# A change to a kernel

A Trainium2 kernel in Tile for eight cores. Each change is traced through the code before it is run; then its result is given, and at the end why.

## The inputs

From the reference program:

~~~python
D_MODEL = 1024
BATCH = 1
SEQ = 512
DEPTH = 1
ROPE_THETA = 10000.0
NORM_EPS = 1e-6
GN_EPS = 1e-5
RET_HEADS = 4
RET_DK = 64
RET_DV = 128
RET_CHUNK = 128
NSA_HEADS = 8
NSA_KV_HEADS = 2
NSA_DK = 64
NSA_GROUP = NSA_HEADS // NSA_KV_HEADS
CMP_BLOCK = 32
CMP_STRIDE = 16
CMP_HID = 256
SLC_BLOCK = 64
SLC_TOPK = 16
SLC_LOCAL = 2
WINDOW = 512
NSA_QBLOCK = 128
SEL_BIG = 1e9
NEG = -1e30
D_RET = RET_HEADS * RET_DV
D_NSA = NSA_HEADS * NSA_DK
D_MIX = D_RET + D_NSA
RET_QK = RET_HEADS * RET_DK
NSA_KV = NSA_KV_HEADS * NSA_DK
NSA_GATES = 3 * NSA_HEADS
SPLITS = [RET_QK, RET_QK, D_RET, D_RET, D_NSA] + [NSA_KV] * 6 + [NSA_GATES]
IN_COLS = sum(SPLITS)
D_FF = 2816
CONV_WIDTH = 3
kernel_name = 'hybrid_retention_nsa_convffn_sandwich'
_drawn_inputs = setup_float32
def setup_float32(seed: int = 0) -> dict:
    key = jax.random.key(0)
    ks = jax.random.split(key, 20)
    L = DEPTH
    def nrm(k, shape, scale):
        return jax.random.normal(k, shape, jnp.float32) * scale
    def gain(k, shape):
        return 1.0 + 0.02 * jax.random.normal(k, shape, jnp.float32)
    return {
        'x': nrm(ks[0], (BATCH, SEQ, D_MODEL), 1.0),
        'norm_mix_pre': gain(ks[1], (L, D_MODEL)),
        'w_in': nrm(ks[2], (L, D_MODEL, IN_COLS), D_MODEL ** -0.5),
        'ret_gn_w': gain(ks[3], (L, D_RET)),
        'cmp_k_pos': nrm(ks[4], (L, CMP_BLOCK, NSA_DK), 0.02),
        'cmp_k_w1': nrm(ks[5], (L, CMP_BLOCK * NSA_DK, CMP_HID), (CMP_BLOCK * NSA_DK) ** -0.5),
        'cmp_k_w2': nrm(ks[6], (L, CMP_HID, NSA_DK), CMP_HID ** -0.5),
        'cmp_v_pos': nrm(ks[7], (L, CMP_BLOCK, NSA_DK), 0.02),
        'cmp_v_w1': nrm(ks[8], (L, CMP_BLOCK * NSA_DK, CMP_HID), (CMP_BLOCK * NSA_DK) ** -0.5),
        'cmp_v_w2': nrm(ks[9], (L, CMP_HID, NSA_DK), CMP_HID ** -0.5),
        'w_out': nrm(ks[10], (L, D_MIX, D_MODEL), D_MIX ** -0.5),
        'norm_mix_post': gain(ks[11], (L, D_MODEL)),
        'norm_ffn_pre': gain(ks[12], (L, D_MODEL)),
        'ffn_w_up': nrm(ks[13], (L, D_MODEL, 2 * D_FF), D_MODEL ** -0.5),
        'ffn_conv': nrm(ks[14], (L, CONV_WIDTH, 2 * D_FF), CONV_WIDTH ** -0.5),
        'ffn_w_down': nrm(ks[15], (L, D_FF, D_MODEL), D_FF ** -0.5),
        'norm_ffn_post': gain(ks[16], (L, D_MODEL)),
    }
def setup_float32(seed=0):
    import zlib
    import numpy as np
    out = dict(_drawn_inputs(seed))
    spreads = {}
    factors = {'ret_gn_w': 3.929,
     'cmp_k_pos': 64.0,
     'cmp_v_pos': 6.579,
     'norm_mix_post': 3.439,
     'norm_ffn_pre': 3.483,
     'norm_ffn_post': 17.482}
    for name, (base, spread) in spreads.items():
        noise = np.random.default_rng([zlib.crc32(name.encode()), seed]).standard_normal(out[name].shape)
        drawn = base * np.exp(spread * noise) if base else spread * noise
        out[name] = __import__('jax').numpy.asarray(drawn.astype(out[name].dtype))
    for name, factor in factors.items():
        out[name] = (out[name] * factor).astype(out[name].dtype)
    return out
def setup_inputs():
    return {k: jnp.asarray(v).astype(jnp.bfloat16) for k, v in setup_float32(0).items()}
~~~

## The kernel

This version passes the check below. Parts that the changes do not touch are left out, as marked.

~~~python
import numpy as np
import ml_dtypes
import concourse.bass as bass
from concourse import mybir
BF = mybir.dt.bfloat16
F32 = mybir.dt.float32
AF = mybir.ActivationFunctionType
ALU = mybir.AluOpType
AX = mybir.AxisListType
GROUPS = [list(range(8))]
EPS = 1e-6
GN_EPS = 1e-5
# ... lines 13 to 25 left out
def _tables():
# ... lines 27 to 30 left out
    cs = np.stack([np.cos(ang), np.sin(ang)], 1)
    ret = np.zeros((4, 128, 2, 512))
    for h in range(4):
        lg = np.log(1.0 - 2.0 ** (-5.0 - h))
        f = np.exp(lg * (t - 256.0))
        ret[h, :64] = cs[:64] * f
        ret[h, 64:] = cs[64:] / f * 0.125
# ... lines 38 to 47 left out
    r2 = np.zeros((128, 128))
    r2[:64, :64] = rot
    r2[64:, 64:] = rot
    c["r2"] = r2
    idup = np.zeros((128, 128))
    idup[:64, :64] = np.eye(64)
    idup[:64, 64:] = np.eye(64)
    c["idup"] = idup
    rdup = np.zeros((128, 128))
    rdup[:64, :64] = rot
    rdup[:64, 64:] = rot
    c["rdup"] = rdup
# ... lines 60 to 63 left out
    c["mc"] = np.where(ok > 0, 0.0, NEG).reshape(128, 128)
    c["ok"] = ok.reshape(128, 128)
    ce = 16 * n + 31
    ca = inv[p % 32][:, None] * ce[None, :]
    c["ccos"] = np.cos(ca)
    c["csin"] = np.sin(ca)
# ... lines 70 to 74 left out
    return _bf(np.concatenate([c[k] for k in names], 1)), offs, _bf(cs.reshape(128, 1024)), _bf(ret.reshape(4, 128, 1024))
def kernel(tc, ins, outs):
    from concourse.masks import make_identity
    nc = tc.nc
    V, S, T, G = nc.vector, nc.scalar, nc.tensor, nc.gpsimd
    const_np, offs, cs_np, ret_np = _tables()
    const_d = nc.inline_tensor(const_np, name="tconst")
    cs_d = nc.inline_tensor(cs_np, name="tcs")
    ret_d = nc.inline_tensor(ret_np, name="tret")
    x = ins["x"][0]
    w_in = ins["w_in"][0].rearrange("(k p) c -> p k c", p=128)
    w_out = ins["w_out"][0]
    w_up = ins["ffn_w_up"][0].rearrange("(k p) c -> p k c", p=128)
    w_dn = ins["ffn_w_down"][0]
    out = outs[0][0]
    with (
        tc.sbuf_pool(name="sb", bufs=1) as sb,
        tc.sbuf_pool(name="wk", bufs=2) as wk,
        tc.tile_pool(name="ps", bufs=1, space=bass.MemoryType.PSUM) as ps,
    ):
        def mm(dt=F32, shape=(128, 512)):
            return ps.tile(list(shape), dt, name="mm", tag="mm", bufs=4)
        def tpb(shape=(128, 1024)):
            return ps.tile(list(shape), BF, name="tp", tag="tp", bufs=2)
        def ob(shape=(128, 512)):
            return ps.tile(list(shape), F32, name="ob", tag="ob", bufs=2)
        x_sb = sb.tile([128, 4, 1024], BF, name="x_sb", tag="x8")
        for i in range(4):
            nc.sync.dma_start(out=x_sb[:, i], in_=x[128 * i:128 * (i + 1), :])
        nw = sb.tile([8, 128], BF, name="nw")
        S.dma_start(out=nw[:], in_=ins["norm_mix_pre"][0].rearrange("(k p) -> k p", p=128))
        posw = sb.tile([8, 128], BF, name="posw")
        S.dma_start(out=posw[:, 0:64], in_=ins["cmp_k_pos"][0])
        S.dma_start(out=posw[:, 64:128], in_=ins["cmp_v_pos"][0])
        zt = sb.tile([128, 512], BF, name="zt")
        V.memset(zt[:], 0.0)
# ... lines 111 to 117 stand in the diff
            return cst[0:rows, o:o + n]
        pid = nc.sync.partition_id()
        g = pid // 4
        b = (pid // 2) % 2
        p = pid % 2
        rh = pid // 2
# ... lines 124 to 126 left out
        wkk = sb.tile([128, 8, 64], BF, name="wkk")
        wr = sb.tile([128, 8, 128], BF, name="wr")
        wc = sb.tile([128, 8, 128], BF, name="wc")
        wt = sb.tile([128, 8, 195], BF, name="wt")
        wg = sb.tile([128, 8, 24], BF, name="wg")
        def wload(dst, off, n=64):
# ... lines 133 to 147 stand in the diff
        nc.sync.dma_start(
            out=rcs[:], in_=ret_d[bass.ds(rh, 1), :, :].rearrange("o p (a t) -> p (o a) t", a=2)
# ... lines 150 to 156 stand in the diff
        nc.sync.dma_start(out=w2[:, 1], in_=ins["cmp_v_w2"][0].rearrange("(m p) c -> p m c", p=128))
# ... lines 158 to 185 stand in the diff
        nwT = sb.tile([128, 8], F32, name="nwT")
        V.tensor_copy(nwT[:], nwp[:, 0:8])
# ... lines 188 to 243 stand in the diff
        V.tensor_tensor(
            out=blk[:].rearrange("p l n -> p n l"),
# ... lines 246 to 253 stand in the diff
            for l in range(8):
                T.matmul(hk[:, 31 * m:31 * m + 31], w1[0:64, l, 128 * m:128 * m + 128], blk[0:64, l, :],
                         start=(l == 0), stop=(l == 7))
                T.matmul(hv[:, 31 * m:31 * m + 31], w1[64:128, l, 128 * m:128 * m + 128], blk[64:128, l, :],
                         start=(l == 0), stop=(l == 7))
        hpart = sb.tile([128, 124], BF, name="hpart")
        S.copy(hpart[:, 0:62], hk[:, 0:62])
        S.copy(hpart[:, 62:124], hv[:, 0:62])
        hall = sb.tile([128, 8, 124], BF, name="hall")
        with tc.collective(replica_groups=GROUPS, shared_outs=[hall[:]], sems=1) as cc:
# ... lines 264 to 284 stand in the diff
            pw = pt[:, 0:390].rearrange("p (i c) -> p i c", i=2)
            for ii in range(2):
                i = 2 * h + ii
# ... lines 288 to 299 stand in the diff
        negm = sb.tile([128, 4, 2], F32, name="negm")
        rsum = sb.tile([128, 4, 2], F32, name="rsum")
        pbs = {}
        def scores(i):
            L = 128 * (i + 1)
            pb = sb.tile([128, 2, L], BF, name=f"pb{i}")
            pbs[i] = pb
            if i == 0:
                scs = [mm(), mm()]
                for h in range(2):
                    T.matmul(scs[h][:, 0:384], ident[:], C("m01"), start=True, stop=False, skip_group_check=True)
                for ii, o in ((0, 0), (1, 128)):
                    for h in range(2):
                        hs = slice(64 * h, 64 * h + 64)
                        T.matmul(scs[h][:, o:o + 128 * ii + 128], qT[hs, 128 * ii:128 * ii + 128], kT[hs, 0:128 * ii + 128],
                                 start=False, stop=True, skip_group_check=True)
                views = [scs[h][:, 0:128] for h in range(2)]
                pbs["v1"] = [scs[h][:, 128:384] for h in range(2)]
            elif i == 1:
                views = pbs["v1"]
            else:
                scs = [mm(), mm()]
                for h in range(2):
                    hs = slice(64 * h, 64 * h + 64)
                    T.matmul(scs[h][:, 0:L], qT[hs, 128 * i:L], kT[hs, 0:L], start=True, stop=False, skip_group_check=True)
                for h in range(2):
                    T.matmul(scs[h][:, 128 * i:L], ident[:], C("m1"), start=False, stop=True, skip_group_check=True)
                views = [scs[h][:, 0:L] for h in range(2)]
            for h in range(2):
                V.tensor_reduce(out=negm[:, i, h:h + 1], in_=views[h], axis=AX.X, op=ALU.max, negate=True)
            for h in range(2):
                S.activation(pb[:, h], views[h], AF.Exp, bias=negm[:, i, h:h + 1], accum_out=rsum[:, i, h:h + 1])
        pTs = {}
        def ptrans(i):
            L = 128 * (i + 1)
            tp = tpb()
            tv = tp[:, 0:2 * L].rearrange("p (h k) -> p h k", h=2)
            for h in range(2):
                for j in range(i + 1):
                    T.transpose(tv[:, h, 128 * j:128 * j + 128], pbs[i][:, h, 128 * j:128 * j + 128], ident[:])
            pT = sb.tile([128, 2, L], BF, name=f"pT{i}")
            V.tensor_copy(pT[:], tv)
            pTs[i] = pT
# ... lines 343 to 352 stand in the diff
        T.matmul(pr[:], C("r2"), abr[:, 1], start=False, stop=True)
        rqT = sb.tile([64, 512], BF, name="rqT")
        rkT = sb.tile([64, 512], BF, name="rkT")
        S.copy(rqT[:], pr[0:64, :])
# ... lines 357 to 379 stand in the diff
                T.matmul(oR[:, i], ao[:, aidx[(j, i)]], vR[:, j], start=(j == 0), stop=False)
            T.matmul(oR[:, i], ad[:, i], vR[:, i], start=(i == 0), stop=True)
        st = sb.tile([128, 4, 6], F32, name="st")
        for i in range(4):
            V.bn_stats(out=st[:, i], in_=oR[:, i])
        stall = sb.tile([128, 8, 24], F32, name="stall")
        with tc.collective(replica_groups=GROUPS, shared_outs=[stall[:]], sems=1) as cc:
            (rv_,) = cc.sems
            inc = cc.remote_dma_broadcast_einops(
                stall[:], st[:].rearrange("p i s -> p (i s)"), remote_sem=rv_, repeat="R p f -> S p R f")
            cc.wait_inc(rv_, inc, acquire=[stall[:]])
        hx = sb.tile([128, 4, 31], F32, name="hx")
        g4 = V.snap((pv // 4) * 4)
        V.tensor_reduce(out=hx[:].rearrange("p a n -> p (a n)"), in_=hall[:, bass.ds(g4, 4), :].rearrange("p r c -> p c r"),
                        axis=AX.X, op=ALU.add)
        hu = sb.tile([128, 4, 31], F32, name="hu")
        V.tensor_mul(hu[:], hx[:], hx[:])
        V.tensor_scalar(out=hu[:], in0=hu[:], scalar1=0.044715, scalar2=1.0, op0=ALU.mult, op1=ALU.add)
        V.tensor_mul(hu[:], hu[:], hx[:])
        S.activation(hu[:], hu[:], AF.Tanh, scale=0.7978845608028654)
# ... lines 400 to 433 stand in the diff
        V.tensor_tensor(out=cx[:], in0=pscv, in1=cm[:].unsqueeze(2).to_broadcast([128, 4, 32]), op=ALU.subtract)
        ce = sb.tile([128, 4, 32], BF, name="ce")
# ... lines 436 to 455 stand in the diff
        V.tensor_copy(st2[:].rearrange("p i r s -> p r i s"),
                      stall[:, bass.ds(r2_, 2), :].rearrange("p r (i s) -> p r i s", i=4))
        for i in range(4):
            V.bn_aggr(out=mv[:, i], in_=st2[:, i].rearrange("p r s -> p (r s)"))
# ... lines 460 to 473 stand in the diff
            with tc.collective(replica_groups=GROUPS, shared_outs=[rcv], sems=1) as cc:
                (rv_,) = cc.sems
                inc = cc.remote_dma_broadcast_einops(rcv, snd, remote_sem=rv_, rearrange="R p S f -> S p R f")
                cc.wait_inc(rv_, inc, acquire=[rcv])
        yT = sb.tile([128, 2, 8, 64], BF, name="yT")
        rcvR = sb.tile([128, 8, 64], BF, name="rcvR")
        rcvN = sb.tile([128, 8, 64], BF, name="rcvN")
        tp = tpb((128, 512))
        for i in range(4):
            T.transpose(tp[:, 128 * i:128 * i + 128], y2[:, i].rearrange("p h d -> p (h d)"), ident[:])
        S.activation(yT[:, 1].rearrange("p s t -> p (s t)"), tp[:], AF.Copy, scale=gnf[:])
        a2a(yT[:, 1], rcvR[:])
        coef = sb.tile([128, 4, 2], F32, name="coef")
        V.reciprocal(coef[:], rsum[:])
        V.tensor_mul(coef[:], coef[:], gat[:, :, 0:2])
# ... lines 489 to 492 left out
        bc = lambda c: c.unsqueeze(2).to_broadcast([128, 4, 64])
        V.tensor_mul(y1[:, :, bass.ds(s1, 1), :].rearrange("p i o d -> p i (o d)"), oNv[:, :, 1], bc(coef[:, :, 1]))
        y0 = sb.tile([128, 4, 64], F32, name="y0")
        V.tensor_mul(y0[:], oNv[:, :, 0], bc(coef[:, :, 0]))
        V.tensor_mul(yc[:], oC, bc(csum[:]))
        V.tensor_add(y1[:, :, bass.ds(s0, 1), :].rearrange("p i o d -> p i (o d)"), yc[:], y0[:])
        tp = tpb((128, 512))
        for i in range(4):
            T.transpose(tp[:, 128 * i:128 * i + 128], y1[:, i].rearrange("p h d -> p (h d)"), ident[:])
        V.tensor_copy(yT[:, 0].rearrange("p s t -> p (s t)"), tp[:])
        a2a(yT[:, 0], rcvN[:])
        wo = sb.tile([128, 8, 1024], BF, name="wo")
        G.tensor_copy(wo[0:1, 0:8:4, 0:1], hall[0:1, 0:1, 0:1].to_broadcast([1, 2, 1]))
        for q in range(2):
            nc.sync.dma_start(out=wo[:, 4 * q:4 * q + 4], in_=w_out[512 * q:512 * q + 512, :].rearrange("(k p) c -> p k c", p=128))
        wu = sb.tile([128, 8, 2, 352], BF, name="wu")
        G.tensor_copy(wu[0:1, 0:8:4, :, 0:1], hall[0:1, 0:1, 0:1].unsqueeze(2).to_broadcast([1, 2, 2, 1]))
        for hf in range(2):
            for s in range(2):
                nc.sync.dma_start(
                    out=wu[:, 4 * hf:4 * hf + 4, s],
                    in_=w_up[:, 4 * hf:4 * hf + 4, bass.ds(pid * 352 + 2816 * s, 352)],
                )
        wd = sb.tile([128, 3, 8, 1024], BF, name="wd")
        widths = (128, 128, 96)
        def wdload(j, q):
            n = widths[j]
            nc.sync.dma_start(
                out=wd[0:n, j, 4 * q:4 * q + 4],
                in_=w_dn.rearrange("(r f) c -> f r c", r=8)[128 * j:128 * j + n, 4 * q:4 * q + 4, :],
# ... lines 523 to 557 stand in the diff
        rsumT = sb.tile([128, 4, 64], BF, name="rsumT")
        rr2 = rcvR[:].rearrange("p (k o) t -> p k o t", o=2)
        V.tensor_add(rsumT[:], rr2[:, :, 0], rr2[:, :, 1])
        for k in range(4):
            for hf in range(2):
                T.matmul(res[64 * hf:64 * hf + 64, :], rsumT[:, k], wo[:, k, 512 * hf:512 * hf + 512],
                         start=False, stop=False, skip_group_check=True)
        rn = rcvN[:].rearrange("p (g b q) t -> p g b q t", g=2, b=2)
        V.tensor_add(ysum[:].rearrange("p (g q) t -> p g q t", g=2), rn[:, :, 0], rn[:, :, 1])
        for k in range(4):
# ... lines 568 to 597 stand in the diff
        aT = sb.tile([128, 3, 8, 64], BF, name="aT")
# ... lines 599 to 614 stand in the diff
                                       in1=cv[0:n, 1:512], op0=ALU.mult, op1=ALU.add)
                V.scalar_tensor_tensor(out=cv[0:n, 2:512], in0=pu[0:n, 0:510], scalar=cwT[0:n, q, 0:1],
                                       in1=cv[0:n, 2:512], op0=ALU.mult, op1=ALU.add)
                cs_.append(cv)
            ge = wk.tile([128, 512], F32, name="ge")
            S.activation(ge[0:n], cs_[0][0:n], AF.Gelu_apprx_tanh)
            V.tensor_mul(aT[0:n, j].rearrange("p s t -> p (s t)"), ge[0:n], cs_[1][0:n])
            a2a(aT[0:n, j], rcvF[0:n, j])
        def down(j):
            n = widths[j]
            for R in range(8):
# ... lines 626 to 640 stand in the diff
        with tc.collective(replica_groups=GROUPS, shared_outs=[fa[:]], sems=1) as cc:
            (rv_,) = cc.sems
            inc = cc.remote_dma_broadcast_einops(fa[:], fo[:], remote_sem=rv_, repeat="R p f -> S p R f")
            cc.wait_inc(rv_, inc, acquire=[fa[:]])
        for hf in range(2):
            nc.sync.dma_start(out=out.rearrange("(r t) c -> t r c", t=64)[:, :, 512 * hf:512 * hf + 512],
                              in_=fa[64 * hf:64 * hf + 64])
~~~

## The check

Each version is built for the chip and then run in the instruction-level simulator with its race detector on. The run must end, and the outputs must be finite and agree with the reference within bounds. A version can fail by a data race, a semaphore race, a deadlock, NaN or inf, wrong values, a read of memory that it has not written, or a refusal by the build. The simulator fills memory that was never written with NaN and refuses most reads of bytes that still belong to an earlier tile. Tile gives a tile its slot at its first write; tiles of one tag take their slots in the order in which the code first writes them, while other ready work may be reordered; a deadlock over slots is found when the kernel is built.

## Change 1, to the kernel above

~~~diff
--- before.py
+++ after.py
@@ -111,7 +111,11 @@
         ident = sb.tile([128, 128], BF, name="ident")
         make_identity(nc, ident[:])
         mhalf = sb.tile([128, 4], F32, name="mhalf")
-        G.memset(mhalf[:], -0.5)
+        V.memset(mhalf[:], -0.5)
+        one = sb.tile([128, 128], BF, name="one")
+        V.memset(one[:], 1.0)
+        epst = sb.tile([128, 1], F32, name="epst")
+        V.memset(epst[:], EPS)
         cst = sb.tile([128, const_np.shape[1]], BF, name="cst")
         def C(nm, rows=128):
             o, n = offs[nm]
@@ -133,15 +137,15 @@
             nc.sync.dma_start(out=dst, in_=w_in[:, :, bass.ds(off, n)])
         wload(wc[:, :, 0:64], g * 64 + 2048)
         wload(wc[:, :, 64:128], g * 64 + 2176)
+        wload(wkk[:], b * 256 + g * 64 + 2304)
+        cs = sb.tile([128, 2, 512], BF, name="cs")
+        nc.sync.dma_start(out=cs[:], in_=cs_d[:, :].rearrange("p (a t) -> p a t", a=2))
         wload(wq[:, :, 0:64], h0 * 64 + 1536)
         wload(wq[:, :, 64:128], h1 * 64 + 1536)
-        cs = sb.tile([128, 2, 512], BF, name="cs")
-        nc.sync.dma_start(out=cs[:], in_=cs_d[:, :].rearrange("p (a t) -> p a t", a=2))
         w1 = sb.tile([128, 8, 256], BF, name="w1")
         nc.sync.dma_start(out=w1[0:64], in_=ins["cmp_k_w1"][0].rearrange("(l d) h -> d l h", d=64))
         nc.sync.dma_start(out=w1[64:128], in_=ins["cmp_v_w1"][0].rearrange("(l d) h -> d l h", d=64))
         nc.sync.dma_start(out=cst[:], in_=const_d[:, :])
-        wload(wkk[:], b * 256 + g * 64 + 2304)
         wload(wr[:, :, 0:64], rh * 64)
         wload(wr[:, :, 64:128], rh * 64 + 256)
         rcs = sb.tile([128, 2, 512], BF, name="rcs")
@@ -150,7 +154,7 @@
         )
         wload(wg[:], 2816, 24)
         wload(wt[:, :, 0:64], b * 256 + g * 64 + 2432)
-        wload(wt[:, :, 67:131], pid * 64 + 512)
+        wload(wt[:, :, 64:128], pid * 64 + 512)
         wload(wt[:, :, 131:195], pid * 64 + 1024)
         w2 = sb.tile([128, 2, 2, 64], BF, name="w2")
         nc.sync.dma_start(out=w2[:, 0], in_=ins["cmp_k_w2"][0].rearrange("(m p) c -> p m c", p=128))
@@ -158,28 +162,31 @@
         gn = sb.tile([128, 1], BF, name="gn")
         for hf in range(2):
             nc.sync.dma_start(out=gn[64 * hf:64 * hf + 64], in_=ins["ret_gn_w"][0].rearrange("(p o) -> p o", o=1))
-        cw = sb.tile([3, 2, 352], BF, name="cw")
-        nc.sync.dma_start(out=cw[:, 0], in_=ins["ffn_conv"][0][:, bass.ds(pid * 352, 352)])
-        nc.sync.dma_start(out=cw[:, 1], in_=ins["ffn_conv"][0][:, bass.ds(pid * 352 + 2816, 352)])
+        cw = sb.tile([3, 2, 384], BF, name="cw")
+        G.memset(cw[:], 0.0)
         xo = sb.tile([128, 512], BF, name="xo")
         wb = sb.tile([128, 3, 512], BF, name="wb")
-        for hf in range(2):
-            nc.sync.dma_start(out=xo[64 * hf:64 * hf + 64], in_=x[bass.ds(pid * 64, 64), 512 * hf:512 * hf + 512])
-        for j, nm in enumerate(("norm_mix_post", "norm_ffn_pre", "norm_ffn_post")):
+        def late_loads():
+            nc.sync.dma_start(out=cw[:, 0, 0:352], in_=ins["ffn_conv"][0][:, bass.ds(pid * 352, 352)])
+            nc.sync.dma_start(out=cw[:, 1, 0:352], in_=ins["ffn_conv"][0][:, bass.ds(pid * 352 + 2816, 352)])
             for hf in range(2):
-                nc.sync.dma_start(
-                    out=wb[64 * hf:64 * hf + 64, j],
-                    in_=ins[nm][0:1, 512 * hf:512 * hf + 512].to_broadcast([64, 512]),
-                )
+                nc.sync.dma_start(out=xo[64 * hf:64 * hf + 64], in_=x[bass.ds(pid * 64, 64), 512 * hf:512 * hf + 512])
+                wbv = wb[64 * hf:64 * hf + 64]
+                for j, nm in enumerate(("norm_mix_post", "norm_ffn_pre", "norm_ffn_post")):
+                    nc.sync.dma_start(
+                        out=wbv[:, j], in_=ins[nm][0:1, 512 * hf:512 * hf + 512].to_broadcast([64, 512]),
+                    )
         pg = G.partition_id()
         gg = (pg // 4) * 4 + (pg % 2) * 2
         gb = (pg // 2) % 2
         goffs = [(gb + 1) * 8 + gg + gb, (gb + 1) * 8 + gg + 1 - gb, gg + gb]
         for j, go in enumerate(goffs):
-            G.tensor_copy(wt[:, :, 64 + j:65 + j], wg[:, :, bass.ds(go, 1)])
-        wm = mm()
-        for _ in range(10):
-            T.matmul(wm[:], zt[:, 0:128], zt[:], start=True, stop=True)
+            G.tensor_copy(wt[:, :, 128 + j:129 + j], wg[:, :, bass.ds(go, 1)])
+        def warm(n):
+            wm = mm()
+            for _ in range(n):
+                T.matmul(wm[:], zt[:, 0:128], zt[:], start=True, stop=True)
+        warm(7)
         nwp = tpb((128, 16))
         T.transpose(nwp[:, 0:8], nw[:], ident[0:8, 0:8])
         T.transpose(nwp[:, 8:16], posw[:], ident[0:8, 0:8])
@@ -188,56 +195,67 @@
         posT = sb.tile([128, 8], BF, name="posT")
         V.tensor_copy(posT[:], nwp[:, 8:16])
         ss = sb.tile([128, 4], F32, name="ss")
-        rs = sb.tile([128, 4], F32, name="rs")
-        dg = sb.tile([128, 4, 128], BF, name="dg")
         hT = sb.tile([128, 8, 512], BF, name="hT", tag="h8")
+        def sumsq(i, e):
+            junk = wk.tile([128, 1024], BF, name="junk", tag="cv0")
+            if e is S:
+                S.activation(junk[:], x_sb[:, i], AF.Square, accum_out=ss[:, i:i + 1])
+            else:
+                e.scalar_tensor_tensor(
+                    out=junk[:], in0=x_sb[:, i], scalar=1.0, in1=x_sb[:, i],
+                    op0=ALU.mult, op1=ALU.mult, accum_out=ss[:, i:i + 1],
+                )
+        sumsq(0, S)
+        sumsq(1, V)
         for h in range(2):
-            for i in (2 * h, 2 * h + 1):
-                junk = wk.tile([128, 1024], BF, name="junk")
-                if i % 2 == 0:
-                    S.activation(junk[:], x_sb[:, i], AF.Square, accum_out=ss[:, i:i + 1])
-                else:
-                    V.scalar_tensor_tensor(
-                        out=junk[:], in0=x_sb[:, i], scalar=1.0, in1=x_sb[:, i],
-                        op0=ALU.mult, op1=ALU.mult, accum_out=ss[:, i:i + 1],
-                    )
-                G.tensor_scalar(out=rs[:, i:i + 1], in0=ss[:, i:i + 1], scalar1=1.0 / 1024, scalar2=EPS,
-                                op0=ALU.mult, op1=ALU.add)
-                G.tensor_tensor(out=rs[:, i:i + 1], in0=rs[:, i:i + 1], in1=mhalf[:, 0:1], op=ALU.pow)
-                V.tensor_scalar(out=dg[:, i], in0=ident[:], scalar1=rs[:, i:i + 1], scalar2=None, op0=ALU.mult)
-            for kb in range(4):
-                tp = mm()
-                tv = tp[:].rearrange("p (k t) -> p k t", k=2)
+            for kb in range(2):
+                tp = tpb()
+                tv = tp[:].rearrange("p (k t) -> p k t", k=4)
                 for i in (2 * h, 2 * h + 1):
-                    for k in range(2):
-                        T.matmul(tv[:, k, 128 * (i - 2 * h):128 * (i - 2 * h + 1)],
-                                 x_sb[:, i, 128 * (2 * kb + k):128 * (2 * kb + k + 1)], dg[:, i], start=True, stop=True)
-                for k in range(2):
-                    kk = 2 * kb + k
+                    for k in range(4):
+                        T.transpose(tv[:, k, 128 * (i - 2 * h):128 * (i - 2 * h + 1)],
+                                    x_sb[:, i, 128 * (4 * kb + k):128 * (4 * kb + k + 1)], ident[:])
+                for k in range(4):
+                    kk = 4 * kb + k
                     dst = hT[:, kk, 256 * h:256 * h + 256]
-                    if k == 0:
+                    if k < 2 or (k == 2 and kb == 0):
                         V.tensor_scalar(out=dst, in0=tv[:, k], scalar1=nwT[:, kk:kk + 1], scalar2=None, op0=ALU.mult)
                     else:
                         S.activation(dst, tv[:, k], AF.Copy, scale=nwT[:, kk:kk + 1])
+        sumsq(2, V)
+        sumsq(3, S)
+        rs = sb.tile([128, 4], F32, name="rs")
+        G.tensor_scalar(out=rs[:], in0=ss[:], scalar1=1.0 / 1024, scalar2=EPS, op0=ALU.mult, op1=ALU.add)
+        G.tensor_tensor(out=rs[:], in0=rs[:], in1=mhalf[:], op=ALU.pow)
+        dg = sb.tile([128, 4, 128], BF, name="dg")
+        for i in range(4):
+            V.tensor_scalar(out=dg[:, i], in0=ident[:], scalar1=rs[:, i:i + 1], scalar2=None, op0=ALU.mult)
         def proj(w, n):
             pt = mm()
             for k in range(8):
                 T.matmul(pt[0:n, :], w[:, k, :], hT[:, k, :], start=(k == 0), stop=(k == 7))
             return pt
         def ropeab(pt, n, tab):
-            xb = wk.tile([128, 512], BF, name="xb")
+            xb = wk.tile([128, 512], BF, name="xb", tag="xb")
             S.copy(xb[0:n], pt[0:n, :])
-            ab = wk.tile([128, 2, 512], BF, name="ab")
+            ab = wk.tile([128, 2, 512], BF, name="ab", tag="cv1")
             V.tensor_mul(ab[0:n, 0], xb[0:n], tab[0:n, 0])
             V.tensor_mul(ab[0:n, 1], xb[0:n], tab[0:n, 1])
             return ab
         qT = sb.tile([128, 512], BF, name="qT")
         kT = sb.tile([128, 512], BF, name="kT")
         pt = proj(wc, 128)
+        pk_ = proj(wkk, 64)
+        rp = mm()
+        T.matmul(rp[:], one[:], dg[:].rearrange("p i t -> p (i t)"), start=True, stop=True)
+        rbc = sb.tile([128, 512], BF, name="rbc")
+        S.copy(rbc[:], rp[:])
+        kvc = sb.tile([128, 512], BF, name="kvc")
+        V.tensor_mul(kvc[:], pt[:], rbc[:])
+        csr = sb.tile([128, 2, 512], BF, name="csr")
+        G.tensor_tensor(out=csr[:], in0=cs[:], in1=rbc[:].unsqueeze(1).to_broadcast([128, 2, 512]), op=ALU.mult)
         blk = sb.tile([128, 8, 31], BF, name="blk")
         pv = V.partition_id()
-        kvc = sb.tile([128, 512], BF, name="kvc")
-        V.tensor_copy(kvc[:], pt[:])
         kv16 = kvc[:].rearrange("p (n l) -> p n l", l=16)
         n0 = V.snap((pv // 2) % 2)
         l0 = V.snap((pv % 2) * 8)
@@ -246,8 +264,9 @@
             in0=kv16[:, bass.ds(n0, 31), bass.ds(l0, 8)],
             in1=posT[:].unsqueeze(1).to_broadcast([128, 31, 8]), op=ALU.add,
         )
+        abk = ropeab(pk_, 64, csr)
         pq = proj(wq, 128)
-        abq = ropeab(pq, 128, cs)
+        abq = ropeab(pq, 128, csr)
         hk = mm()
         hv = mm()
         for m in range(2):
@@ -264,21 +283,22 @@
             (rv_,) = cc.sems
             inc = cc.remote_dma_broadcast_einops(hall[:], hpart[:], remote_sem=rv_, repeat="R p f -> S p R f")
             cc.wait_inc(rv_, inc, acquire=[hall[:]])
+        late_loads()
+        rcr = sb.tile([128, 2, 512], BF, name="rcr")
+        G.tensor_tensor(out=rcr[:], in0=rcs[:], in1=rbc[:].unsqueeze(1).to_broadcast([128, 2, 512]), op=ALU.mult)
+        pr = mm()
+        T.matmul(pr[:], C("idup", 64), abk[0:64, 0], start=True, stop=False)
+        T.matmul(pr[:], C("rdup", 64), abk[0:64, 1], start=False, stop=True)
+        S.copy(kT[:], pr[:])
         pr = mm()
         T.matmul(pr[:], ident[:], abq[:, 0], start=True, stop=False)
         T.matmul(pr[:], C("r2"), abq[:, 1], start=False, stop=True)
         S.activation(qT[:], pr[:], AF.Copy, scale=0.125)
-        pk_ = proj(wkk, 64)
-        abk = ropeab(pk_, 64, cs)
-        prr = proj(wr, 128)
-        pr = mm()
-        T.matmul(pr[:], C("idup", 64), abk[0:64, 0], start=True, stop=False)
-        T.matmul(pr[:], C("rdup", 64), abk[0:64, 1], start=False, stop=True)
-        S.copy(kT[:], pr[:])
-        abr = ropeab(prr, 128, rcs)
-        vN = sb.tile([128, 4, 64], BF, name="vN")
-        vR = sb.tile([128, 4, 64], BF, name="vR")
-        gth = sb.tile([128, 4, 3], F32, name="gth")
+        vNR = sb.tile([128, 4, 128], BF, name="vNR")
+        vN = vNR[:, :, 0:64]
+        vR = vNR[:, :, 64:128]
+        gr = sb.tile([128, 4, 67], F32, name="gr")
+        gth = sb.tile([128, 4, 67], F32, name="gth")
         sg = sb.tile([128, 4, 64], BF, name="sg")
         def tokproj(h):
             pt = mm()
@@ -288,12 +308,11 @@
                 for k in range(8):
                     T.matmul(pw[:, ii], hT[:, k, 128 * i:128 * i + 128], wt[:, k, :], start=(k == 0), stop=(k == 7))
             sl = slice(2 * h, 2 * h + 2)
-            V.tensor_copy(vN[:, sl], pw[:, :, 0:64])
-            S.copy(vR[:, sl], pw[:, :, 67:131])
-            S.activation(gth[:, sl], pw[:, :, 64:67], AF.Tanh, scale=0.5)
-            th = wk.tile([128, 2, 64], F32, name="th")
-            S.activation(th[:], pw[:, :, 131:195], AF.Tanh, scale=0.5)
-            V.scalar_tensor_tensor(out=sg[:, sl], in0=th[:], scalar=1.0, in1=pw[:, :, 131:195],
+            rsl = rs[:, sl].unsqueeze(2)
+            V.tensor_mul(gr[:, sl], pw[:, :, 128:195], rsl.to_broadcast([128, 2, 67]))
+            V.tensor_mul(vNR[:, sl], pw[:, :, 0:128], rsl.to_broadcast([128, 2, 128]))
+            S.activation(gth[:, sl], gr[:, sl], AF.Tanh, scale=0.5)
+            V.scalar_tensor_tensor(out=sg[:, sl], in0=gth[:, sl, 3:67], scalar=1.0, in1=gr[:, sl, 3:67],
                                    op0=ALU.add, op1=ALU.mult)
         oN = ob()
         oNv = oN[:].rearrange("p (i h d) -> p i h d", i=4, h=2)
@@ -343,10 +362,15 @@
         def pvmm(i):
             for h in range(2):
                 for j in range(i + 1):
-                    T.matmul(oNv[:, i, h], pTs[i][:, h, 128 * j:128 * j + 128], vN[:, j, :], start=(j == 0), stop=(j == i))
+                    T.matmul(oNv[:, i, h], pTs[i][:, h, 128 * j:128 * j + 128], vN[:, j], start=(j == 0), stop=(j == i))
         oRC = ob()
         oR = oRC[:, 0:256].rearrange("p (i d) -> p i d", i=4)
         oC = oRC[:, 256:512].rearrange("p (i d) -> p i d", i=4)
+        scores(0)
+        scores(1)
+        prr = proj(wr, 128)
+        abr = ropeab(prr, 128, rcr)
+        scores(2)
         tokproj(0)
         pr = mm()
         T.matmul(pr[:], ident[:], abr[:, 0], start=True, stop=False)
@@ -357,23 +381,27 @@
         V.tensor_copy(rkT[:], pr[64:128, :])
         tokproj(1)
         gat = sb.tile([128, 4, 3], F32, name="gat")
-        V.tensor_scalar(out=gat[:], in0=gth[:], scalar1=0.5, scalar2=0.5, op0=ALU.mult, op1=ALU.add)
+        V.tensor_scalar(out=gat[:], in0=gth[:, :, 0:3], scalar1=0.5, scalar2=0.5, op0=ALU.mult, op1=ALU.add)
+        scores(3)
+        ptrans(0)
+        ptrans(1)
         pd = mm()
         for i in range(4):
             T.matmul(pd[:, 128 * i:128 * i + 128], rkT[:, 128 * i:128 * i + 128], rqT[:, 128 * i:128 * i + 128],
                      start=True, stop=True)
         pa = mm()
         T.matmul(pa[:, 0:384], rkT[:, 0:128], rqT[:, 128:512], start=True, stop=True)
-        pc = mm()
-        T.matmul(pc[:, 0:256], rkT[:, 128:256], rqT[:, 256:512], start=True, stop=True)
-        T.matmul(pc[:, 256:384], rkT[:, 256:384], rqT[:, 384:512], start=True, stop=True)
         ad = sb.tile([128, 4, 128], BF, name="ad")
         V.tensor_mul(ad[:], pd[:].rearrange("p (i k) -> p i k", i=4), C("tri").unsqueeze(1).to_broadcast([128, 4, 128]))
         ao = sb.tile([128, 6, 128], BF, name="ao")
         S.copy(ao[:, 0:3], pa[:, 0:384].rearrange("p (i k) -> p i k", i=3))
+        pc = mm()
+        T.matmul(pc[:, 0:256], rkT[:, 128:256], rqT[:, 256:512], start=True, stop=True)
+        T.matmul(pc[:, 256:384], rkT[:, 256:384], rqT[:, 384:512], start=True, stop=True)
         S.copy(ao[:, 3:6], pc[:, 0:384].rearrange("p (i k) -> p i k", i=3))
-        scores(0)
-        scores(1)
+        pvmm(0)
+        pvmm(1)
+        ptrans(2)
         aidx = {(0, 1): 0, (0, 2): 1, (0, 3): 2, (1, 2): 3, (1, 3): 4, (2, 3): 5}
         for i in range(4):
             for j in range(i):
@@ -400,34 +428,29 @@
         hid = sb.tile([128, 4, 32], BF, name="hid")
         V.memset(hid[:], 0.0)
         V.scalar_tensor_tensor(out=hid[:, :, 0:31], in0=hu[:], scalar=1.0, in1=hx[:], op0=ALU.add, op1=ALU.mult)
-        scores(2)
-        ptrans(0)
-        ptrans(1)
-        pk = mm()
+        cb = mm()
+        pk, pv_, pk2 = cb[0:64, 0:32], cb[0:32, 32:96], cb[0:64, 96:128]
+        psc = cb[:, 128:256]
         for m in range(2):
-            T.matmul(pk[0:64, 0:32], w2[:, 0, m, :], hid[:, m, :], start=(m == 0), stop=(m == 1))
+            T.matmul(pk, w2[:, 0, m, :], hid[:, m, :], start=(m == 0), stop=(m == 1))
+        for m in range(2):
+            T.matmul(pv_, hid[:, 2 + m, :], w2[:, 1, m, :], start=(m == 0), stop=(m == 1))
         kab = sb.tile([64, 2, 32], BF, name="kab")
-        V.tensor_mul(kab[:, 0], pk[0:64, 0:32], C("ccos", 64))
-        V.tensor_mul(kab[:, 1], pk[0:64, 0:32], C("csin", 64))
-        pv_ = mm()
-        for m in range(2):
-            T.matmul(pv_[0:32, 0:64], hid[:, 2 + m, :], w2[:, 1, m, :], start=(m == 0), stop=(m == 1))
+        V.tensor_mul(kab[:, 0], pk, C("ccos", 64))
+        V.tensor_mul(kab[:, 1], pk, C("csin", 64))
         vc = sb.tile([32, 64], BF, name="vc")
-        S.activation(vc[:], pv_[0:32, 0:64], AF.Copy, scale=0.5)
-        pvmm(0)
-        pvmm(1)
-        pk2 = mm()
-        T.matmul(pk2[0:64, 0:32], ident[0:64, 0:64], kab[:, 0], start=True, stop=False)
-        T.matmul(pk2[0:64, 0:32], C("r2", 64)[:, 0:64], kab[:, 1], start=False, stop=True)
+        S.activation(vc[:], pv_, AF.Copy, scale=0.5)
+        pvmm(2)
+        ptrans(3)
+        T.matmul(pk2, ident[0:64, 0:64], kab[:, 0], start=True, stop=False)
+        T.matmul(pk2, C("r2", 64)[:, 0:64], kab[:, 1], start=False, stop=True)
         kcT = sb.tile([64, 32], BF, name="kcT")
-        S.activation(kcT[:], pk2[0:64, 0:32], AF.Copy, scale=0.5)
-        scores(3)
-        ptrans(2)
-        psc = mm()
-        pscv = psc[:, 0:128].rearrange("p (i n) -> p i n", i=4)
-        T.matmul(psc[:, 0:128], ident[:], C("mc"), start=True, stop=False, skip_group_check=True)
+        S.activation(kcT[:], pk2, AF.Copy, scale=0.5)
+        pscv = psc.rearrange("p (i n) -> p i n", i=4)
+        T.matmul(psc, ident[:], C("mc"), start=True, stop=False, skip_group_check=True)
         for i in range(4):
             T.matmul(pscv[:, i], qT[0:64, 128 * i:128 * i + 128], kcT[:], start=False, stop=True, skip_group_check=True)
+        pvmm(3)
         cm = sb.tile([128, 4], F32, name="cm")
         V.tensor_reduce(out=cm[:], in_=pscv, axis=AX.X, op=ALU.max)
         cx = sb.tile([128, 4, 32], F32, name="cx")
@@ -436,20 +459,23 @@
         S.activation(ce[:], cx[:], AF.Exp)
         V.tensor_mul(ce[:], ce[:], C("ok").rearrange("p (i n) -> p i n", i=4))
         csum = sb.tile([128, 4], F32, name="csum")
+        tp = tpb((32, 512))
+        for i in range(4):
+            T.transpose(tp[:, 128 * i:128 * i + 128], ce[:, i], ident[:])
+        pcT = sb.tile([32, 512], BF, name="pcT")
+        S.copy(pcT[:], tp[:])
         V.tensor_reduce(out=csum[:], in_=ce[:], axis=AX.X, op=ALU.add)
         V.tensor_scalar(out=csum[:], in0=csum[:], scalar1=1e-30, scalar2=None, op0=ALU.max)
         V.reciprocal(csum[:], csum[:])
         V.tensor_mul(csum[:], csum[:], gat[:, :, 2])
-        pvmm(2)
-        ptrans(3)
-        tp = tpb((32, 512))
-        for i in range(4):
-            T.transpose(tp[:, 128 * i:128 * i + 128], ce[:, i], ident[:])
-        pcT = sb.tile([32, 512], BF, name="pcT")
-        S.copy(pcT[:], tp[:])
-        pvmm(3)
         for i in range(4):
             T.matmul(oC[:, i], pcT[:, 128 * i:128 * i + 128], vc[:], start=True, stop=True)
+        tp = tpb((128, 24))
+        cwT = sb.tile([128, 6, 3], F32, name="cwT")
+        tpv = tp[:].rearrange("p (j w) -> p j w", j=6)
+        for q in range(6):
+            T.transpose(tpv[:, q, 0:3], cw[:, q // 3, 128 * (q % 3):128 * (q % 3) + 128], ident[0:3, 0:3])
+        V.tensor_copy(cwT[:], tpv[:, :, 0:3])
         r2_ = V.snap((pv // 2) * 2)
         mv = sb.tile([128, 4, 2], F32, name="mv")
         st2 = sb.tile([128, 4, 2, 6], F32, name="st2")
@@ -460,14 +486,15 @@
         grs = sb.tile([128, 4], F32, name="grs")
         G.tensor_scalar(out=grs[:], in0=mv[:, :, 1], scalar1=GN_EPS, scalar2=None, op0=ALU.add)
         G.tensor_tensor(out=grs[:], in0=grs[:], in1=mhalf[:, 0:4], op=ALU.pow)
-        yr = sb.tile([128, 4, 64], BF, name="yr")
-        for i in range(4):
-            V.tensor_scalar(out=yr[:, i], in0=oR[:, i], scalar1=mv[:, i, 0:1], scalar2=grs[:, i:i + 1],
-                            op0=ALU.subtract, op1=ALU.mult)
+        yr = sb.tile([128, 4, 64], F32, name="yr")
+        for i in range(4):
+            V.scalar_tensor_tensor(out=yr[:, i], in0=oR[:, i], scalar=mv[:, i, 0:1], in1=sg[:, i],
+                                   op0=ALU.subtract, op1=ALU.mult)
         y2 = sb.tile([128, 4, 2, 64], BF, name="y2")
         G.memset(y2[:], 0.0)
         p1 = V.snap(pv % 2)
-        V.tensor_mul(y2[:, :, bass.ds(p1, 1), :].rearrange("p i o d -> p i (o d)"), yr[:], sg[:])
+        V.tensor_mul(y2[:, :, bass.ds(p1, 1), :].rearrange("p i o d -> p i (o d)"), yr[:],
+                     grs[:].unsqueeze(2).to_broadcast([128, 4, 64]))
         gnf = sb.tile([128, 1], F32, name="gnf")
         G.tensor_scalar(out=gnf[:], in0=gn[:], scalar1=0.5, scalar2=None, op0=ALU.mult)
         def a2a(snd, rcv):
@@ -523,35 +550,35 @@
             )
         def gate(dst, src):
             G.tensor_copy(dst, src.to_broadcast(list(dst.shape)))
-        gate(wd[0:1, 0, 0:8:4, 0:1], rcvN[0:1, 0:1, 0:1])
-        gate(wd[0:1, 1, 0:1, 0:1], rcvN[0:1, 0:1, 0:1])
+        gate(wd[0:1, 0, 0:8:4, 0:1], stall[0:1, 0:1, 0:1])
         wdload(0, 0)
         wdload(0, 1)
-        wdload(1, 0)
-        tp = tpb((128, 24))
-        cwT = sb.tile([128, 6, 3], F32, name="cwT")
-        tpv = tp[:].rearrange("p (j w) -> p j w", j=6)
-        V.memset(cwT[:], 0.0)
-        for s in range(2):
-            for j in range(3):
-                n = widths[j]
-                T.transpose(tpv[0:n, 3 * s + j, 0:3], cw[:, s, 128 * j:128 * j + n], ident[0:3, 0:3])
-                V.tensor_copy(cwT[0:n, 3 * s + j], tpv[0:n, 3 * s + j, 0:3])
         blk2 = sb.tile([128, 128], F32, name="blk2")
         for hf in range(2):
             r = slice(64 * hf, 64 * hf + 64)
             G.tensor_scalar(out=blk2[r].rearrange("p (a q) -> p a q", a=2),
                             in0=ident[r, r].unsqueeze(1).to_broadcast([64, 2, 64]), scalar1=1.0 / 1024, scalar2=None, op0=ALU.mult)
-        def rstd_tok(src, nm):
-            sq = wk.tile([128, 512], BF, name="sq")
-            s_ = sb.tile([128, 1], F32, name=f"s{nm}")
-            S.activation(sq[:], src, AF.Square, accum_out=s_[:])
+        def combine(s_, n):
             pm = mm()
-            T.matmul(pm[:, 0:1], blk2[:], s_[:], start=True, stop=True)
+            T.matmul(pm[:, 0:n], blk2[:], s_, start=True, stop=True)
+            return pm
+        def rsqrt(src, nm, bias=True):
+            sd = sb.tile([128, 1], F32, name=f"sd{nm}")
+            S.activation(sd[:], src, AF.Sqrt, bias=epst[:] if bias else 0.0)
             rr = sb.tile([128, 1], F32, name=f"rr{nm}")
-            V.tensor_scalar(out=rr[:], in0=pm[:, 0:1], scalar1=EPS, scalar2=None, op0=ALU.add)
-            G.tensor_tensor(out=rr[:], in0=rr[:], in1=mhalf[:, 0:1], op=ALU.pow)
+            V.reciprocal(rr[:], sd[:])
             return rr
+        dmy = sb.tile([128, 2], F32, name="dmy")
+        S.activation(dmy[:, 0:1], epst[:], AF.Sqrt)
+        sx = sb.tile([128, 1], F32, name="sx")
+        jx = wk.tile([128, 512], BF, name="jx", tag="xb")
+        V.scalar_tensor_tensor(out=jx[:], in0=xo[:], scalar=1.0, in1=xo[:], op0=ALU.mult, op1=ALU.mult, accum_out=sx[:])
+        pm = combine(sx[:], 1)
+        m3 = sb.tile([128, 1], F32, name="m3")
+        V.tensor_scalar(out=m3[:], in0=pm[:, 0:1], scalar1=EPS, scalar2=None, op0=ALU.add)
+        Bw = sb.tile([128, 512], BF, name="Bw")
+        G.tensor_tensor(out=Bw[:], in0=xo[:], in1=wb[:, 1], op=ALU.mult)
+        warm(7)
         ysum = sb.tile([128, 4, 64], BF, name="ysum")
         res = ob()
         T.matmul(res[:], zt[:, 0:128], zt[:], start=True, stop=False, skip_group_check=True)
@@ -568,30 +595,54 @@
             for hf in range(2):
                 T.matmul(res[64 * hf:64 * hf + 64, :], ysum[:, k], wo[:, 4 + k, 512 * hf:512 * hf + 512],
                          start=False, stop=(k == 3), skip_group_check=True)
-        ra = rstd_tok(res[:], "a")
+        s3 = sb.tile([128, 3], F32, name="s3")
+        sq = wk.tile([128, 512], BF, name="sq", tag="xb")
+        S.activation(sq[:], res[:], AF.Square, accum_out=s3[:, 0:1])
         mw = sb.tile([128, 512], F32, name="mw")
         V.tensor_mul(mw[:], res[:], wb[:, 0])
+        sq = wk.tile([128, 512], BF, name="sq", tag="xb")
+        S.activation(sq[:], mw[:], AF.Square, accum_out=s3[:, 1:2])
+        jx = wk.tile([128, 512], BF, name="jx", tag="xb")
+        V.scalar_tensor_tensor(out=jx[:], in0=mw[:], scalar=2.0, in1=xo[:], op0=ALU.mult, op1=ALU.mult,
+                               accum_out=s3[:, 2:3])
+        Aw = sb.tile([128, 512], BF, name="Aw")
+        G.tensor_tensor(out=Aw[:], in0=mw[:], in1=wb[:, 1], op=ALU.mult)
+        pm = combine(s3[:], 3)
+        ra = rsqrt(pm[:, 0:1], "a")
+        u = sb.tile([128, 1], F32, name="u")
+        V.scalar_tensor_tensor(out=u[:], in0=pm[:, 1:2], scalar=ra[:], in1=pm[:, 2:3], op0=ALU.mult, op1=ALU.add)
+        V.scalar_tensor_tensor(out=u[:], in0=u[:], scalar=ra[:], in1=m3[:], op0=ALU.mult, op1=ALU.add)
+        V.tensor_scalar(out=u[:], in0=u[:], scalar1=EPS, scalar2=None, op0=ALU.max)
+        rb = rsqrt(u[:], "b", bias=False)
+        S.activation(dmy[:, 1:2], epst[:], AF.Gelu_apprx_tanh)
+        dgb = sb.tile([128, 2, 128], BF, name="dgb")
+        V.tensor_scalar(out=dgb[:, 1], in0=ident[:], scalar1=rb[:], scalar2=None, op0=ALU.mult)
+        V.tensor_scalar(out=dgb[:, 0], in0=ident[:], scalar1=rb[:], scalar2=ra[:], op0=ALU.mult, op1=ALU.mult)
+        ph = mm()
+        for k in range(4):
+            ksl = slice(128 * k, 128 * k + 128)
+            T.matmul(ph[:, ksl], Bw[:, ksl], dgb[:, 1], start=True, stop=False)
+            T.matmul(ph[:, ksl], Aw[:, ksl], dgb[:, 0], start=False, stop=True)
+        h2x = []
+        for q in range(2):
+            h2 = sb.tile([128, 256], BF, name=f"h2{q}")
+            if q == 0:
+                V.tensor_copy(h2[:], ph[:, 0:256])
+            else:
+                S.copy(h2[:], ph[:, 256:512])
+            h2a = sb.tile([128, 8, 4, 64], BF, name=f"h2a{q}")
+            h2x.append(h2a)
+            with tc.collective(replica_groups=GROUPS, shared_outs=[h2a[:]], sems=1) as cc:
+                (rv_,) = cc.sems
+                inc = cc.remote_dma_broadcast_einops(
+                    h2a[:].rearrange("p r m t -> p r (m t)"), h2[:], remote_sem=rv_, repeat="R p f -> S p R f")
+                cc.wait_inc(rv_, inc, acquire=[h2a[:]])
         x2 = sb.tile([128, 512], F32, name="x2")
         V.scalar_tensor_tensor(out=x2[:], in0=mw[:], scalar=ra[:], in1=xo[:], op0=ALU.mult, op1=ALU.add)
-        rb = rstd_tok(x2[:], "b")
-        xw = sb.tile([128, 512], BF, name="xw")
-        V.tensor_mul(xw[:], x2[:], wb[:, 1])
-        dgb = sb.tile([128, 128], BF, name="dgb")
-        V.tensor_scalar(out=dgb[:], in0=ident[:], scalar1=rb[:], scalar2=None, op0=ALU.mult)
-        ph = mm()
-        for k in range(4):
-            T.matmul(ph[:, 128 * k:128 * k + 128], xw[:, 128 * k:128 * k + 128], dgb[:], start=True, stop=True)
-        h2 = sb.tile([128, 512], BF, name="h2")
-        S.copy(h2[:, 0:256], ph[:, 0:256])
-        V.tensor_copy(h2[:, 256:512], ph[:, 256:512])
-        h2a = sb.tile([128, 8, 8, 64], BF, name="h2a", tag="h8")
-        with tc.collective(replica_groups=GROUPS, shared_outs=[h2a[:]], sems=1) as cc:
-            (rv_,) = cc.sems
-            inc = cc.remote_dma_broadcast_einops(
-                h2a[:].rearrange("p r m t -> p r (m t)"), h2[:], remote_sem=rv_, repeat="R p f -> S p R f")
-            cc.wait_inc(rv_, inc, acquire=[h2a[:]])
-        gate(wd[0:1, 1, 4:5, 0:1], h2a[0:1, 0, 0:1, 0:1])
-        gate(wd[0:1, 2, 0:8:4, 0:1], h2a[0:1, 0, 0:1, 0:1])
+        warm(8)
+        gate(wd[0:1, 1, 0:8:4, 0:1], h2x[1][0:1, 0, 0:1, 0:1])
+        gate(wd[0:1, 2, 0:8:4, 0:1], h2x[1][0:1, 0, 0:1, 0:1])
+        wdload(1, 0)
         wdload(1, 1)
         wdload(2, 0)
         wdload(2, 1)
@@ -599,16 +650,23 @@
         rcvF = sb.tile([128, 3, 8, 64], BF, name="rcvF")
         res2 = ob()
         T.matmul(res2[:], zt[:, 0:128], zt[:], start=True, stop=False, skip_group_check=True)
+        def up_mm(pu, j, s, q):
+            n = widths[j]
+            for kq in range(4):
+                m = 4 * (kq % 2) + 2 * q + kq // 2
+                T.matmul(pu[0:n, :].rearrange("p (r t) -> p r t", r=8), wu[:, m, s, 128 * j:128 * j + n],
+                         h2x[q][:, :, kq, :], start=(q == 0 and kq == 0), stop=(q == 1 and kq == 3))
+        pus = {}
         def up(j):
             n = widths[j]
             cs_ = []
             for s in range(2):
-                pu = mm()
-                for kk in range(8):
-                    m = 4 * (kk % 2) + kk // 2
-                    T.matmul(pu[0:n, :].rearrange("p (r t) -> p r t", r=8), wu[:, m, s, 128 * j:128 * j + n],
-                             h2a[:, :, kk, :], start=(kk == 0), stop=(kk == 7))
-                cv = wk.tile([128, 512], F32, name=f"cv{s}")
+                if (j, s) not in pus:
+                    pus[j, s] = mm()
+                    up_mm(pus[j, s], j, s, 0)
+                pu = pus[j, s]
+                up_mm(pu, j, s, 1)
+                cv = wk.tile([128, 512], F32, name=f"cv{s}", tag=f"cv{s}")
                 q = 3 * s + j
                 S.activation(cv[0:n], pu[0:n, :], AF.Copy, scale=cwT[0:n, q, 2:3])
                 V.scalar_tensor_tensor(out=cv[0:n, 1:512], in0=pu[0:n, 0:511], scalar=cwT[0:n, q, 1:2],
@@ -626,15 +684,24 @@
                 for hf in range(2):
                     T.matmul(res2[64 * hf:64 * hf + 64, :], rcvF[0:n, j, R], wd[0:n, j, R, 512 * hf:512 * hf + 512],
                              start=False, stop=(j == 2 and R == 7), skip_group_check=True)
+        for j in range(2):
+            for s in range(2):
+                pus[j, s] = mm()
+                up_mm(pus[j, s], j, s, 0)
         up(0)
         up(1)
+        up(2)
         down(0)
-        up(2)
         down(1)
+        S.activation(dmy[:, 0:1], epst[:], AF.Sqrt)
         down(2)
-        rc = rstd_tok(res2[:], "c")
+        sc_ = sb.tile([128, 1], F32, name="sc_")
+        sq = wk.tile([128, 512], BF, name="sq", tag="xb")
+        S.activation(sq[:], res2[:], AF.Square, accum_out=sc_[:])
         fw = sb.tile([128, 512], F32, name="fw")
         V.tensor_mul(fw[:], res2[:], wb[:, 2])
+        pm = combine(sc_[:], 1)
+        rc = rsqrt(pm[:, 0:1], "c")
         fo = sb.tile([128, 512], BF, name="fo")
         V.scalar_tensor_tensor(out=fo[:], in0=fw[:], scalar=rc[:], in1=x2[:], op0=ALU.mult, op1=ALU.add)
         fa = sb.tile([128, 8, 512], BF, name="fa", tag="x8")
~~~

### Trace

1. Hunks in the diff's order.
- Constants: `mhalf` moves to V; `one`, `epst` are new.
- Loads: `wkk` and `cs` issue earlier. `wt` becomes v 0:64, vR 64:128, gates 128:131, g 131:195. `cw` is padded to 384, and `late_loads` moves five kinds of load later.
- Norm: `hT` holds x times gain, unscaled; the token scale enters through `rbc`, `csr`, `rcr` and `rs`.
- Attention: scores, transposes, retention and PV are reordered. `cb` packs four small products into one bank.
- Group norm: `grs` is applied after `sg`.
- FFN: `rsqrt`, `s3`, `u`, a split gather `h2x`, early halves in `pus`. Tags `cv0`, `cv1`, `xb` are shared in `wk`; `h2a` leaves `h8`.

2. `wt`: loads write 0:64, 64:128, 131:195, and G writes `wt[:, :, 128 + j:129 + j]`, columns 128, 129, 130. All 195 columns are written once. In `tokproj`, `pw[:, :, 128:195]` is 67 wide, so `gr[..., 0:3]` holds gates and 3:67 holds g, which is how `gth` is later sliced.

3. Is the token scale applied exactly once? `rp` is ones times `dg`, so every partition of column (i,t) receives rs[t,i]. `kvc` takes `rbc`; q and k take `csr`; retention takes `rcr`; v, vR, gates and g take `rsl` by token partition. `blk` adds the position after scaling. Each route has one factor.

4. Norm transposes: `tpb()` is 1024 bf16, 2048 bytes, one bank. With k=4 each block is 256 wide, filled by two 128-column transposes. kb=0 drains k=0,1,2 on V and 3 on S; kb=1 drains 0,1 on V and 2,3 on S. All eight `kk` are written for each h. `rs` is formed after the four `sumsq` calls.

5. `mm` has four slots. Can its order lock? `pt`, `pk_`, `rp`, `pq` fill them; `hk` reads `blk`, which waits for `kvc` to drain `pt`, and that needs `rp` and `rbc`, both queued earlier. `scores(0)` holds two until `scores(1)` drains them; `prr` and one of `scores(2)` fill the rest, and the other waits on work already coded. `pus` takes four after `ph` and `warm(8)`; `up(2)` needs slots that `up(0)` drains. No wait points forward.

6. `cb` in one bank: can a later `start=True` erase an open group? `pk` closes at m=1 before `pv_` starts, `pv_` before `pk2`. `psc` starts on all partitions and then adds four blocks without start. The Trainium skill's PSUM page says a `first_mm` clears bits over bank times quadrant, so a `pk2` start falling inside `psc` would drop the mask in partitions 0 to 63. `kcT` reads `pk2` on S in that bank, `psc` is coded after it, and the bank tracking orders that pair. The adds also read `kcT`. The order holds.

7. `cw` is zeroed whole, then loaded 0:352. For q=5 the slice is 256:384, so 96 taps and 32 zeros. `tpv[:, q, 0:3]` starts at byte 8q; the odd count zeroes only slot 3, which is unread. `cwT` is fully written before `up`.

8. Names and order: `pvmm(0)` follows both `tokproj` calls and `ptrans(0)`; `pvmm(2)` follows `ptrans(2)`; `pvmm(3)` follows `ptrans(3)`. `late_loads()` runs before `xo`, `wb`, `cw` are read. `wd` blocks 0, 1 and 2 each keep both `wdload` calls.

9. Space, in bytes, from printed shapes. Through the loads about 38048 (`cst` estimated at 2688); through `tokproj` about 62048; through `y0` about 90976. `wo`, `wu`, `wd` add 76800 to give 167776. The FFN tiles, with 8192 for `h2a`, bring 194784. `wk` holds 4096+4096+2048+4096=14336. The sum is 209120 against about 212,800. `cst` and the left-out `wq`, `y1`, `yc` rest on inferred sizes, so the fit is close but stands.

10. FFN index: `h2` column block kk=4q+kq carries hf=kk%2 and k=kk//2, feature block 4·hf+k. The code has `m = 4 * (kq % 2) + 2 * q + kq // 2`. For q=0,kq=0: 0; q=0,kq=3: 5; q=1,kq=3: 7. These agree. Start is at q=0,kq=0 and stop at q=1,kq=3, each in its own bank.

11. Algebra of `u`: x2 = mw·ra + xo, so mean x2² = ra²·mean(mw²) + ra·mean(2·mw·xo) + mean(xo²). `s3` holds the first sums, `m3` the last plus EPS. `dgb[:, 0]` is rb·ra for `Aw`, `dgb[:, 1]` rb for `Bw`. Correct.

12. Operands of `u`: `in0=pm[:, 1:2], scalar=ra[:], in1=pm[:, 2:3]`. Both tensor inputs are in PSUM. The skill's PSUM page allows at most one and says the second is read as zeros with no error reported. On the chip the cross term would vanish. How large is that? mw·ra has rms near 3.44 and xo near 1; the cross mean is about 2·3.44/32=0.2 in a total near 12.8, so rb moves by under one percent per token typically. `rc` then renormalises the FFN output, which absorbs much of it. So the values would likely stay near the reference either way. Whether the builder refuses two PSUM inputs, no printed line tells.

13. Other operands: `yr` reads `oR` in PSUM and `sg` in SBUF; `gr` and `vNR` take one PSUM input; G touches SBUF only; `dgb` uses two fp32 scalars. These are legal.

14. Weighing: the layout, scale, bank, slot and index questions close. The riskiest access is the double PSUM read in `u`. It breaks a stated chip rule, yet the skill describes it as silent, and step 12 bounds the loss. A build refusal is the main alternative. The forecast is a pass with a real chance of refusal at that line. The riskiest new bank sharing, `cb`, is closed by `S.activation(kcT[:], pk2, AF.Copy, scale=0.5)` ahead of `psc`.

Verdict before the run: it passes the check (chance of passing: 56 in 100).

### Result

The version was refused by the build.

~~~text
ValueError: I-758: both tensor inputs of this Vector instruction are in PSUM, and the engine takes the second as zeros. Copy one of them to SBUF first
I-758 was traced at kernel.py:690
~~~

## Trying a fix

Step 12 already found this fault. The refusal I-758, traced at kernel.py:690, matches its operands: the first scalar_tensor_tensor into `u` takes `pm[:, 1:2]` and `pm[:, 2:3]`, both in PSUM. One must come from SBUF; copying the three sums once to SBUF supplies both, with no other use changed.

~~~diff
--- before.py
+++ after.py
@@ -611,5 +611,7 @@
         ra = rsqrt(pm[:, 0:1], "a")
         u = sb.tile([128, 1], F32, name="u")
-        V.scalar_tensor_tensor(out=u[:], in0=pm[:, 1:2], scalar=ra[:], in1=pm[:, 2:3], op0=ALU.mult, op1=ALU.add)
+        pms = sb.tile([128, 3], F32, name="pms")
+        V.tensor_copy(pms[:], pm[:, 0:3])
+        V.scalar_tensor_tensor(out=u[:], in0=pms[:, 1:2], scalar=ra[:], in1=pms[:, 2:3], op0=ALU.mult, op1=ALU.add)
         V.scalar_tensor_tensor(out=u[:], in0=u[:], scalar=ra[:], in1=m3[:], op0=ALU.mult, op1=ALU.add)
         V.tensor_scalar(out=u[:], in0=u[:], scalar1=EPS, scalar2=None, op0=ALU.max)
~~~

The first `u` instruction now reads two float32 columns of `pms` in SBUF, both starting at partition 0, so I-758 has no cause there. No other printed Vector instruction has two PSUM tensor inputs. The copy adds 12 bytes per partition before padding, against roughly 3.7 KB left in step 9. The refusal came while tracing, so slot order, SBUF space, races and values after it are all untested; a hidden second fault is the main risk. Chance of passing: 66 in 100.

The patched version passed the check.

The run confirms that the build accepts the `u` line and that slots, space, races and values pass; the patched version was not run on a chip. The patch cures the fault: both sums are now read from SBUF. It gives up no part of the change and adds one small Vector copy ahead of `u`. Column 0 of `pms` is copied but unread, since `rsqrt(pm[:, 0:1], "a")` still reads `pm`.

## Why change 1 failed

The deciding rule is that a Vector instruction may take at most one tensor input from PSUM, pointer scalars not counted. The Trainium skill's page on PSUM states it, and the builder enforces it.

Before the change, `rstd_tok` read one column of `pm` against the immediate `EPS`, and `x2` was formed from `mw` and `xo`, both in SBUF, so no instruction there combined two PSUM sums.

On a chip. The build refuses this version, so no program exists and nothing reaches a chip.

The trace in hindsight. Step 12 quoted the right instruction and the right rule, then went wrong in closing it. It asked how far a lost cross term would move `rb`, called the values near the reference, and left refusal as an open alternative because "no printed line tells". Step 14 then forecast a pass. What was assumed is that a fault the page calls silent on the hardware would be silent in the build too.

The printed check lists "a refusal by the build" among the ways to fail. This instruction breaks a stated operand rule and was refused for it, whatever its numerical weight. The size estimate, 2·3.44/32 ≈ 0.2 against about 12.8, does not bear on the verdict. The remark that `rc` absorbs much of the error was not shown: `rb` acts per token ahead of the convolution over tokens and the Gelu.

The space total in step 9 rests partly on inferred sizes, as it says; the pass of the patched version shows that the tiles fit, not that the total is exact.

To carry over. When a change feeds PSUM results, of one tile or of several, straight into two-input Vector instructions, check that at most one tensor input of each lies in PSUM, not counting pointer scalars. Treat a second one as a likely build refusal, however small its effect on the values.
